# A change to a kernel

A Trainium2 kernel in raw Bass. Each change is traced through the code before it is run; then its result is given, and at the end why.

## The inputs

From the reference program:

~~~python
D_MODEL = 1024
BATCH = 1
SEQ = 1024
DEPTH = 2
DEC_BATCH = 8
DEC_SEQ = 16
PAST_LEN = 512
CHUNK = 64
Q_BLOCK = 128
HEAD_DIM = 64
N_HEADS = D_MODEL // 128
BR_W = N_HEADS * HEAD_DIM
H_A = N_HEADS
HD_A = HEAD_DIM
FORGET_BIAS = 3.0
H_B = N_HEADS
KV_B = max(1, N_HEADS // 4)
G_B = H_B // KV_B
HD_B = HEAD_DIM
WINDOW_B = 128
H_C = N_HEADS
NOPE_C = HEAD_DIM
ROPE_C = HEAD_DIM // 2
VHD_C = HEAD_DIM
Q_RANK = (3 * D_MODEL) // 8
KV_RANK = D_MODEL // 4
ROPE_THETA = 10000.0
LN_EPS = 1e-5
RMS_EPS = 1e-6
ALPHA = (2 * DEPTH) ** 0.25
BETA = (8 * DEPTH) ** -0.25
IN_SIZES = (BR_W, BR_W, BR_W, H_A, BR_W,
            H_B * HD_B, KV_B * HD_B, KV_B * HD_B, BR_W,
            Q_RANK, KV_RANK, ROPE_C, H_C * VHD_C,
            3 * D_MODEL)
IN_OFFSETS = tuple(int(o) for o in np.cumsum(IN_SIZES)[:-1])
N_IN = int(sum(IN_SIZES))
F32 = jnp.float32
kernel_name = 'hybrid_fox_swa_mla_streaming_step'
_drawn_inputs = setup_inputs
def setup_inputs(seed: int = 0) -> dict:
    key = jax.random.key(seed)
    ks = jax.random.split(key, 23)
    nrm = lambda k, shape, s: jax.random.normal(k, shape, F32) * s
    wb = min(WINDOW_B, PAST_LEN)
    return {
        'x_prompt': nrm(ks[0], (BATCH, SEQ, D_MODEL), 1.0),
        'x_sample': nrm(ks[1], (DEC_BATCH, DEC_SEQ, D_MODEL), 1.0),
        'cache_a_k': nrm(ks[2], (DEPTH, DEC_BATCH, PAST_LEN, H_A, HD_A), 1.0),
        'cache_a_v': nrm(ks[3], (DEPTH, DEC_BATCH, PAST_LEN, H_A, HD_A), 1.0),
        'cache_a_logf': jax.nn.log_sigmoid(FORGET_BIAS + nrm(ks[4], (DEPTH, DEC_BATCH, PAST_LEN, H_A), 1.0)),
        'cache_b_k': nrm(ks[5], (DEPTH, DEC_BATCH, wb, KV_B, HD_B), 1.0),
        'cache_b_v': nrm(ks[6], (DEPTH, DEC_BATCH, wb, KV_B, HD_B), 1.0),
        'cache_c_kv': nrm(ks[7], (DEPTH, DEC_BATCH, PAST_LEN, KV_RANK), 1.0),
        'cache_c_pe': nrm(ks[8], (DEPTH, DEC_BATCH, PAST_LEN, ROPE_C), 1.0),
        'ln_in_g': 1.0 + nrm(ks[9], (D_MODEL,), 0.02),
        'ln_in_b': nrm(ks[10], (D_MODEL,), 0.02),
        'w_in': nrm(ks[11], (DEPTH, D_MODEL, N_IN), D_MODEL ** -0.5),
        'b_f': FORGET_BIAS + nrm(ks[12], (DEPTH, H_A), 0.1),
        'w_uq': nrm(ks[13], (DEPTH, Q_RANK, H_C, NOPE_C + ROPE_C), Q_RANK ** -0.5),
        'w_uk': nrm(ks[14], (DEPTH, KV_RANK, H_C, NOPE_C), KV_RANK ** -0.5),
        'w_uv': nrm(ks[15], (DEPTH, KV_RANK, H_C, VHD_C), KV_RANK ** -0.5),
        'q_norm_g': 1.0 + nrm(ks[16], (DEPTH, Q_RANK), 0.02),
        'kv_norm_g': 1.0 + nrm(ks[17], (DEPTH, KV_RANK), 0.02),
        'sinks': nrm(ks[18], (DEPTH, H_B), 0.5),
        'w_br': nrm(ks[19], (DEPTH, 3, BR_W, D_MODEL), BETA * BR_W ** -0.5),
        'w_o': nrm(ks[20], (DEPTH, D_MODEL, D_MODEL), BETA * D_MODEL ** -0.5),
        'ln_g': 1.0 + nrm(ks[21], (DEPTH, D_MODEL), 0.02),
        'ln_b': nrm(ks[22], (DEPTH, D_MODEL), 0.02),
    }
def setup_inputs(seed=0):
    import zlib
    import numpy as np
    out = dict(_drawn_inputs(seed))
    spreads = {}
    factors = {'cache_a_k': 5.262,
     'cache_a_v': 4.029,
     'cache_a_logf': 8.0,
     'cache_c_kv': 8.0,
     'cache_c_pe': 8.0,
     'ln_in_g': 2.835,
     'ln_in_b': 2.719,
     'w_uq': 7.647,
     'w_uk': 8.0,
     'w_uv': 6.214,
     'q_norm_g': 8.0,
     'kv_norm_g': 2.956,
     'sinks': 29.176}
    for name, (base, spread) in spreads.items():
        noise = np.random.default_rng([zlib.crc32(name.encode()), seed]).standard_normal(out[name].shape)
        drawn = base * np.exp(spread * noise) if base else spread * noise
        out[name] = jnp.asarray(drawn.astype(out[name].dtype))
    for name, factor in factors.items():
        out[name] = (out[name] * factor).astype(out[name].dtype)
    return out
~~~

## The kernel

This version passes the check below. Parts that the changes do not touch are left out, as marked.

~~~python
from contextlib import ExitStack
import numpy as np
import concourse.bass as bass
from concourse import mybir
F32 = mybir.dt.float32
F32R = mybir.dt.float32r
BF16 = mybir.dt.bfloat16
ALU = mybir.AluOpType
ACT = mybir.ActivationFunctionType
AXX = mybir.AxisListType.X
ds = bass.ds
P = 128
D = 1024
DEPTH = 2
SEQ = 1024
NB, TS, PAST = 8, 16, 512
NT = SEQ // P + 1
PT = SEQ // P
TOK = NT * P
H, HD = 8, 64
BR = H * HD
KVB = 2
G = H // KVB
RP = 32
QR, KR = 384, 256
DC = HD + RP
# ... lines 27 to 30 left out
KT = D // P
# ... lines 32 to 34 left out
def host_constants():
# ... lines 36 to 46 left out
    qt = i % TS
# ... lines 48 to 63 left out
class Chain:
    def __init__(self, eng, sem, base=0):
        self.eng, self.sem, self.base, self.n = eng, sem, base, 0
    def link(self, ins):
        ins.then_inc(self.sem, 1)
        self.n += 1
        self.eng.wait_ge(self.sem, self.base + self.n)
class Phase:
    def __init__(self, nc, name):
        self.nc, self.name, self.ctx, self.sems = nc, name, ExitStack(), []
    def sb(self, name, shape, dt=F32):
        return self.ctx.enter_context(self.nc.sbuf_tensor(f"{self.name}_{name}", shape, dt))
    def ps(self, name, shape):
        return self.ctx.enter_context(self.nc.psum_tensor(f"{self.name}_{name}", shape, F32))
    def sem(self, name):
        s = self.nc.alloc_semaphore(f"{self.name}_{name}")
        self.sems.append(s)
        return s
    def ring(self, name, n):
        return [self.sem(f"{name}{i}") for i in range(n)]
    def end(self):
        self.nc.clear_and_free_semaphores(self.sems)
        self.nc.all_engine_barrier()
        self.ctx.close()
def rows(t):
    return slice(t * P, (t + 1) * P)
def load_constants(nc, C, T):
    ph = Phase(nc, "const")
# ... lines 92 to 94 left out
    with nc.Block() as block:
        @block.sync
        def _(sp):
            for to, of in ((C["ident"][:], T["c_ident"]), (C["tri"][:], T["c_tri"]),
                           (masks[:, 0:P], T["c_mask_a"]), (masks[:, P:3 * P], T["c_mask_b"]),
                           (masks[:, 3 * P:4 * P], T["c_mask_c"]), (masks[:, 4 * P:], T["c_mask_o"])):
                sp.dma_start(to, of).then_inc(loaded, 16)
            sp.wait_ge(loaded, 16 * 6)
        @block.vector
        def _(dve):
            nc.vector.memset(C["ones"][:], 1.0).then_inc(made, 1)
            nc.vector.memset(C["eps"][:, 0:1], LN_EPS).then_inc(made, 1)
            nc.vector.memset(C["eps"][:, 1:2], RMS_EPS).then_inc(made, 1)
            dve.wait_ge(loaded, 16 * 6)
            nc.vector.tensor_copy(C["ident16"][:], C["ident"][:]).then_inc(made, 1)
            nc.vector.tensor_copy(C["mask_a"][:], masks[:, 0:P]).then_inc(made, 1)
            nc.vector.tensor_copy(C["mask_b"][:], masks[:, P:3 * P]).then_inc(made, 1)
            nc.vector.tensor_copy(C["mask_c"][:], masks[:, 3 * P:4 * P]).then_inc(made, 1)
            nc.vector.tensor_copy(C["mask_o"][:], masks[:, 4 * P:]).then_inc(made, 1)
            dve.wait_ge(made, 8)
    ph.end()
def input_norm(nc, C, T):
    ph = Phase(nc, "norm")
# ... lines 118 to 122 left out
    gb_loaded, chain = ph.sem("gb_loaded"), ph.sem("chain")
# ... lines 124 to 127 left out
    with nc.Block() as block:
        @block.sync
        def _(sp):
            for t in range(NT):
                if t >= N:
                    sp.wait_ge(x_stored[t % N], 16 * (t // N))
                sp.dma_start(x[:, t % N, :], xin[rows(t)] if t < PT else xs).then_inc(x_loaded[t % N], 16)
        @block.scalar
        def _(act):
            def store(t):
                act.wait_ge(normed, t + 1)
                act.dma_start(xout[rows(t)] if t < PT else ys, x[:, t % N, :]).then_inc(x_stored[t % N], 16)
            act.dma_start(gb[:, 0, :], T["ln_in_g"].unsqueeze(0).to_broadcast([P, D])).then_inc(gb_loaded, 16)
            act.dma_start(gb[:, 1, :], T["ln_in_b"].unsqueeze(0).to_broadcast([P, D])).then_inc(gb_loaded, 16)
            for t in range(NT):
                act.wait_ge(var_ready, t + 1)
                nc.scalar.activation(mv[:, t % 2, 2:3], mv[:, t % 2, 1:2], ACT.Sqrt,
                                     bias=C["eps"][:, 0:1]).then_inc(std_ready, 1)
                if t >= 1:
                    store(t - 1)
            store(NT - 1)
            for s in range(N):
                act.wait_ge(x_stored[s], 16 * ((NT + N - 1 - s) // N))
        @block.vector
        def _(dve):
            ch = Chain(dve, chain)
            dve.wait_ge(gb_loaded, 32)
            for t in range(NT):
                dve.wait_ge(x_loaded[t % N], 16 * (t // N + 1))
                norm_rows(nc, dve, ch, x[:, t % N, :], gb, st, mv[:, t % 2, :], var_ready, std_ready, t, normed)
    ph.end()
def norm_rows(nc, dve, ch, x, gb, st, mv, var_ready, std_ready, t, normed):
# ... lines 160 to 166 left out
    nc.vector.tensor_tensor(x, x, gb[:, 1, :], ALU.add).then_inc(normed, 1)
# ... lines 168 to 176 left out
def projections(nc, C, T, S, l):
    ph = Phase(nc, "proj")
    xh, xl = C["xh"], C["xl"]
    raw = ph.sb("raw", [P, 4, 2, 512])
    wh = ph.sb("wh", [P, 2, KT, 512], F32R)
    wl = ph.sb("wl", [P, 2, KT, 512], F32R)
# ... lines 183 to 202 left out
    chain, achain = ph.sem("chain"), ph.sem("achain")
# ... lines 204 to 208 left out
    def load(eng, c, q):
        at = 0
        for col, w in CHUNKS[c][1]:
            eng.dma_start(raw[:, q, :, at:at + w], w_src[l, :, 2 * q:2 * q + 2, ds(col, w)]).then_inc(raw_loaded[q], 16)
            at += w
    with nc.Block() as block:
        @block.sync
        def _(sp):
            for t in range(NT):
                if t >= XA:
                    sp.wait_ge(x_taken, 2 * (t - XA + 1))
                src = T["y_prompt"][0][rows(t)] if t < PT else T["y_sample"].rearrange("b t d -> (b t) d")
                sp.dma_start(xrow[:, t % XA, :], src).then_inc(x_loaded[t % XA], 16)
            def load_ahead(c, q):
                sp.wait_ge(w_ready[(c - 1) % 2], KT * ((c - 1) // 2) + 2 * q + 2)
                load(sp, c, q)
            for q in range(4):
                load_ahead(1, q)
            for c in range(NCH):
                for t in range(NT):
                    sp.wait_ge(out_ready[c % 2], NT * (c // 2) + t + 1)
                    for a, b, to in STORES[CHUNKS[c][0]]:
                        sp.dma_start(to(T, S, l, t), out[:, t % 3, a:b]).then_inc(out_stored[t % 3], 16)
                    if t % 2 == 1 and c + 2 < NCH:
                        load_ahead(c + 2, t // 2)
            for j in range(3):
                sp.wait_ge(out_stored[j], 16 * (stores_before(NCH - 1, j) + 3 * len(STORES[CHUNKS[-1][0]])))
# ... lines 236 to 239 left out
        def split_hi(act, c, u, kt, w=512):
            act.wait_ge(raw_loaded[kt // 2], 16 * raw_loads(c))
            nc.scalar.activation(wh[:, u, kt, 0:w], raw[:, kt // 2, kt % 2, 0:w], ACT.Copy).then_inc(wh_made, 1)
        def split_lo(dve, c, u, kt, w=512):
            dve.wait_ge(wh_made, KT * c + kt + 1)
            nc.vector.tensor_tensor(wl[:, u, kt, 0:w], raw[:, kt // 2, kt % 2, 0:w],
                                    wh[:, u, kt, 0:w].bitcast(F32), ALU.subtract).then_inc(w_ready[u], 1)
        @block.tensor
        def _(pe):
            def turn(t):
                pe.wait_ge(x_loaded[t % XA], 16 * (t // XA + 1))
                for g in range(2):
# ... lines 252 to 254 left out
                    for j in range(4):
                        kt = 4 * g + j
# ... lines 257 to 259 left out
            def tile(k, u, w, t):
# ... lines 261 to 263 left out
                for kt in range(KT):
                    hi, lo = (m[:, kt, t * P:(t + 1) * P] for m in (xh, xl))
# ... lines 266 to 287 left out
        def _(act):
            def x_high(t):
                for g in range(2):
                    n = 2 * t + g
                    act.wait_ge(x_taken, n + 1)
                    nc.scalar.activation(xh[:, 4 * g:4 * g + 4, t * P:(t + 1) * P],
                                         acc[:, 4 + n % 4, :].rearrange("p (j n) -> p j n", j=4),
                                         ACT.Copy).then_inc(xh_made, 1)
# ... lines 296 to 299 left out
            act.dma_start(gq[:], T["q_norm_g"][ds(l, 1), :].to_broadcast([P, QR])).then_inc(tabs, 16)
            act.dma_start(gkv[:], T["kv_norm_g"][ds(l, 1), :].to_broadcast([P, KR])).then_inc(tabs, 16)
# ... lines 302 to 306 left out
            for c in range(NCH):
                kind, u = CHUNKS[c][0], c % 2
                for t in range(NT):
# ... lines 310 to 315 left out
                    if kind in ("aq", "ak", "av"):
                        nc.scalar.activation(out[:, j, :], bank, ACT.Copy,
                                             scale=HD ** -0.5 if kind == "aq" else 1.0).then_inc(out_ready[u], 1)
                    elif kind.startswith("silu"):
                        nc.scalar.activation(sig[:, j, :], bank, ACT.Sigmoid).then_inc(sig_ready, 1)
                    elif kind in ("cq_bk", "bv_ckv"):
                        lat = bank[:, 0:QR] if kind == "cq_bk" else bank[:, 128:128 + KR]
                        n = lat.shape[1]
                        nc.scalar.activation(sig[:, j, 0:n], lat, ACT.Square,
                                             accum_out=ss[:, j:j + 1]).then_inc(achain, 1)
                        n_ss += 1
                        act.wait_ge(achain, n_ss)
                        nc.scalar.activation(ss[:, j:j + 1], ss[:, j:j + 1], ACT.Sqrt, scale=1.0 / n,
                                             bias=C["eps"][:, 1:2]).then_inc(ss_ready, 1)
# ... lines 330 to 334 left out
        def _(dve):
            ch = Chain(dve, chain)
            def x_low(t):
                for g in range(2):
# ... lines 339 to 341 left out
                    nc.vector.tensor_tensor(xl[dst], acc[:, 4 + n % 4, :].rearrange("p (j n) -> p j n", j=4),
                                            xh[dst].bitcast(F32), ALU.subtract).then_inc(xl_made, 1)
# ... lines 344 to 349 left out
            for c in range(NCH):
                kind, u = CHUNKS[c][0], c % 2
                for t in range(NT):
# ... lines 353 to 356 left out
                    if kind.startswith("silu"):
                        n_sig += 1
                        dve.wait_ge(sig_ready, n_sig)
                        nc.vector.tensor_tensor(o, bank, sig[:, j, :], ALU.mult).then_inc(out_ready[u], 1)
                    elif kind == "bq":
# ... lines 362 to 364 left out
                        nc.vector.tensor_scalar(o, sig[:, j, :], HD ** -0.5, None, ALU.mult).then_inc(out_ready[u], 1)
# ... lines 366 to 373 left out
                    elif kind == "bv_ckv":
# ... lines 375 to 381 left out
                        ch.link(nc.vector.tensor_copy(C["forget"][:, t, :], bank[:, 416:424]))
                        rotate(nc, ch, tmp, heads_of(o[:, 384:416], 1), heads_of(bank[:, 384:416], 1), ropec[:, t, :])\
# ... lines 384 to 388 left out
    ph.end()
def heads_of(ap, heads):
    return ap.rearrange("p (h d) -> p h d", h=heads)
def rotate(nc, ch, tmp, out, x, table):
    _, heads, width = x.shape
    half = width // 2
    t3 = heads_of(tmp[:, 0:heads * width], heads)
    cos = table[:, 0:width].unsqueeze(1).to_broadcast([P, heads, width])
    s1 = table[:, width:width + half].unsqueeze(1).to_broadcast([P, heads, half])
    s2 = table[:, width + half:2 * width].unsqueeze(1).to_broadcast([P, heads, half])
    ch.link(nc.vector.tensor_tensor(out, x, cos, ALU.mult))
    ch.link(nc.vector.tensor_tensor(t3[:, :, 0:half], x[:, :, half:width], s1, ALU.mult))
    ch.link(nc.vector.tensor_tensor(t3[:, :, half:width], x[:, :, 0:half], s2, ALU.mult))
    return nc.vector.tensor_tensor(out, out, t3, ALU.add)
# ... lines 403 to 412 left out
STORES = {
    "aq": [(0, 512, _scratch("qa"))],
    "ak": [(0, 512, _tile_of("p_a_k", "s_a_k", *_HEADS))],
    "av": [(0, 512, _tile_of("p_a_v", "s_a_v", *_HEADS))],
    "silu_a": [(0, 512, _scratch("sg0"))],
    "bq": [(0, 512, _scratch("qb"))],
    "silu_b": [(0, 512, _scratch("sg1"))],
    "silu_c": [(0, 512, _scratch("sg2"))],
    "cq_bk": [(0, QR, _scratch("ql")), (QR, 512, _scratch("kb"))],
# ... lines 422 to 493 stand in the diff
    tmp = ph.sb("tmp", [P, 4 * RP])
    rope = ph.sb("rope", [P, NT, 2 * RP])
    tq, tk = ph.ps("tq", [P, 512]), ph.ps("tk", [P, 512])
    aq = ph.ps("aq", [P, 4, 512])
# ... lines 498 to 504 stand in the diff
    stored = ph.ring("stored", 2)
    HQ = H // 2
    ckv, cpe = T["p_c_kv"].rearrange("l b s r -> l (b s) r"), T["p_c_pe"].rearrange("l b s r -> l (b s) r")
    with nc.Block() as block:
        @block.sync
        def _(sp):
            def load(t):
                u = t % RS
                if t >= RS:
                    sp.wait_ge(t_made, t - RS + 1)
                    sp.wait_ge(k_out, t - RS + 1)
                sp.dma_start(ql[:, u, :], S["ql"][rows(t)]).then_inc(rows_loaded[u], 16)
                if t < PT:
# ... lines 518 to 526 stand in the diff
                sp.wait_ge(q_out, t + 1)
                sp.dma_start(S["qc"][rows(t)], qo[:, u].rearrange("p h d -> p (h d)")).then_inc(stored[u], 16)
                if t < PT:
                    sp.wait_ge(k_taken, t + 1)
                    sp.wait_ge(v_out, t + 1)
                    sp.dma_start(S["kc"][rows(t)], ko[:, u].rearrange("p h d -> p (h d)")).then_inc(stored[u], 16)
                    sp.dma_start(S["vc"][rows(t)], vo[:, u, :]).then_inc(stored[u], 16)
                if t + RS < NT:
# ... lines 535 to 578 stand in the diff
            act.dma_start(rope[:], T["c_rope_c"].rearrange("(t p) c -> p t c", p=P)).then_inc(rope_loaded, 16)
            act.dma_start(wk[:], T["w_uk"].rearrange("l (k p) h e -> l p k (h e)", p=P)[l]).then_inc(wkv_loaded, 16)
# ... lines 581 to 588 stand in the diff
                if t >= 2:
                    act.wait_ge(stored[u], 16 * stored_lat(t))
                nc.scalar.activation(qo[:, u, :, 0:HD].rearrange("p (g h) d -> p g h d", g=2),
                                     aq[:, 2 * u:2 * u + 2, 0:HQ * DC].rearrange("p g (h d) -> p g h d", h=HQ)[:, :, :, 0:HD],
                                     ACT.Copy, scale=SCALE_C).then_inc(q_taken, 1)
                if t + 1 < NT:
                    take_turned(t + 1)
                if t < PT:
                    act.wait_ge(kv_made, t + 1)
                    nc.scalar.activation(ko[:, u, :, 0:HD], heads_of(ak[:], H), ACT.Copy).then_inc(k_taken, 1)
# ... lines 599 to 613 stand in the diff
                for g in range(2):
                    x = aq[:, 2 * u + g, 0:HQ * DC].rearrange("p (h d) -> p h d", h=HQ)[:, :, HD:DC]
                    ins = rotate(nc, ch, tmp, qo[:, u, g * HQ:(g + 1) * HQ, HD:DC], x, rope[:, t, :])
                    if g == 0:
                        ch.link(ins)
                ins.then_inc(q_out, 1)
                if t < PT:
                    dve.wait_ge(kv_made, t + 1)
# ... lines 622 to 627 stand in the diff
UNITS = [(kind, pair) for kind in "abc" for pair in range(H // 2)]
SUBS = 2 * PT
ROWS = {"a": HD + 1, "b": HD, "c": DC}
def window(kind, a):
    return list(range(max(a - 1, 0), a + 1) if kind == "b" else range(a + 1))
def copied_groups(kind, a):
    n = len(window(kind, a))
    return [list(range(n))[g:g + 4] for g in range(0, n, 4)]
def preparations(n):
    kind = UNITS[n][0]
# ... lines 638 to 663 left out
def prompt_attention(nc, C, T, S, l):
    ph = Phase(nc, "att")
    order = attention_order()
    EM = DC
    qt, kt = ph.sb("qt", [EM, 2, 2, SEQ]), ph.sb("kt", [EM, 2, 2, SEQ])
# ... lines 669 to 682 left out
    ones_ready, extra_ready, chain = ph.sem("ones_ready"), ph.sem("extra_ready"), ph.sem("chain")
# ... lines 684 to 714 left out
    with nc.Block() as block:
        @block.sync
        def _(sp):
# ... lines 718 to 755 left out
            sp.dma_start(sink[:], T["sinks"][ds(l, 1), :].to_broadcast([P, H])).then_inc(sink_loaded, 16)
            load_gate(0, 1)
            load_vs(1)
            for what, n, *of in order:
# ... lines 760 to 771 left out
                elif what == "back" and of[0] % 4 == 3:
# ... lines 773 to 775 left out
                    sp.wait_ge(o_ready, PT * n + of[0] + 1)
# ... lines 777 to 786 left out
        def _(pool):
            for i in range(0, RING, 2):
                nc.gpsimd.memset(row[:, i, :, HD:HD + 1], 1.0).then_inc(ones_ready, 1)
            for n in range(len(UNITS)):
                for half in range(2):
                    k = slice(4 * half, 4 * half + 4)
                    pool.wait_ge(gw_loaded, 16 * (2 * n + half + 1))
                    if n >= 2:
                        pool.wait_ge(g_made, NT * (n - 1))
                    hi, lo = gwh[:, n % 2, k], gwl[:, n % 2, k]
                    nc.gpsimd.tensor_copy(hi, graw[:]).then_inc(gw_hi, 1)
                    pool.wait_ge(gw_hi, 2 * n + half + 1)
                    nc.gpsimd.tensor_tensor(lo, graw[:], hi.bitcast(F32), ALU.subtract).then_inc(gw_lo, 1)
        @block.tensor
        def _(pe):
# ... lines 802 to 865 left out
            def fill(n, t):
# ... lines 867 to 870 left out
                for k in range(KT):
                    hi, lo = (x[:, k, rows(t)] for x in (xh, xl))
# ... lines 873 to 884 left out
        def _(act):
# ... lines 886 to 896 left out
            def turn(n, m):
                if len(groups["turn", n, m]) == 2:
                    g = groups["turn", n, m][0]
                    act.wait_ge(tr_made, g + 1)
                    nc.scalar.activation(pt[:, m % 2, 0:512], tr[:, g % 2, :], ACT.Copy).then_inc(tr_taken[g % 2], 1)
            def fill(n, t):
# ... lines 903 to 906 left out
                nc.scalar.activation(gout[:, t % 3, :], gacc[:, 0:GW], ACT.Tanh, scale=0.5).then_inc(g_taken, 1)
# ... lines 908 to 917 left out
        def _(dve):
            ch = Chain(dve, chain)
# ... lines 920 to 979 left out
def stream_attention(nc, C, T, S, l):
    ph = Phase(nc, "str")
    U, UC, KB, NK = 2, 3, PAST // P, PAST
    ka, va = ph.sb("ka", [P, U, 4, NK]), ph.sb("va", [P, U, KB, BR])
    kc, pct = ph.sb("kc", [P, UC, KB, KR]), ph.sb("pct", [RP, UC, NK])
    kb, vb = ph.sb("kb", [P, NB, P]), ph.sb("vb", [P, NB, P])
# ... lines 986 to 994 left out
    wkt, wv = ph.sb("wkt", [P, 4, KR]), ph.sb("wv", [P, KR // P, BR])
    lf, lfo = ph.sb("lf", [P, KB, 2, NB, H]), ph.sb("lfo", [P, 2, NB * H])
    win = ph.sb("win", [P, 3 * P + P + 4 * P])
# ... lines 998 to 1012 left out
        ph.sem(n) for n in ("const_f", "const_c", "sel_loaded", "gate_ab", "gate_c", "sink_loaded"))
# ... lines 1014 to 1016 left out
        ph.sem(n) for n in ("zeroed", "lf_ready", "sel_ready", "lfo_ready", "sink_set"))
# ... lines 1018 to 1024 left out
    chain, end_made, res_ready, stored, early_loaded = (
        ph.sem(n) for n in ("chain", "end_made", "res_ready", "stored", "early_loaded"))
# ... lines 1027 to 1037 left out
    with nc.Block() as block:
# ... lines 1039 to 1100 left out
        def _(pool):
            nc.gpsimd.memset(qxa[:], 0.0).then_inc(zeroed, 1)
            nc.gpsimd.memset(qxb[:], 0.0).then_inc(zeroed, 1)
            nc.gpsimd.memset(win[:, 0:3 * P], 0.0).then_inc(zeroed, 1)
            nc.gpsimd.memset(win[:, 4 * P:], 1.0).then_inc(zeroed, 1)
            nc.gpsimd.tensor_copy(win[:, 3 * P:4 * P], C["tri"][:]).then_inc(zeroed, 1)
            pool.wait_ge(const_f, 16 * (KB + 2))
            nc.gpsimd.tensor_copy(lf[:, :, 1], lf[:, :, 0]).then_inc(lf_ready, 1)
            pool.wait_ge(sel_loaded, 32)
            nc.gpsimd.tensor_copy(selr[:], sel[:]).then_inc(sel_ready, 1)
        @block.tensor
        def _(pe):
# ... lines 1113 to 1137 left out
                nc.tensor.matmul(ssa[:, NK:NK + P], lf[:, k].rearrange("p r b h -> p (r b h)"), C["ones"][:],
                                 start=k == 0, stop=False)
# ... lines 1140 to 1158 left out
            def scores_a(n):
# ... lines 1160 to 1163 left out
                cols = slice(n * TS, (n + 1) * TS)
# ... lines 1165 to 1182 left out
            def scores_c(n):
# ... lines 1184 to 1187 left out
                cols = slice(n * TS, (n + 1) * TS)
# ... lines 1189 to 1281 left out
        def _(act):
# ... lines 1283 to 1322 left out
            for r, sem in ((0, gate_ab), (1, gate_ab)):
                for h in range(H):
                    name, tile, cols = (("sg0", sga, slice(h // 2 * P, h // 2 * P + P)),
# ... lines 1326 to 1348 left out
        def _(dve):
            ch = Chain(dve, chain)
# ... lines 1351 to 1353 left out
            for r in range(2):
                ins = nc.vector.tensor_tensor(
# ... lines 1356 to 1364 left out
            def low(cols, bank):
# ... lines 1366 to 1440 left out
            nc.vector.tensor_tensor(res[:], ssa[:, 0:BR], sgc[:], ALU.mult).then_inc(res_ready, 1)
    ph.end()
EARLY = 6
# ... lines 1444 to 1447 left out
def up_projection(nc, C, T, S, l):
    ph = Phase(nc, "up")
    KB = 3 * BR // P
    wh = ph.sb("wh", [P, KB, D], F32R)
    wl = ph.sb("wl", [P, KB, D], F32R)
    raw = ph.sb("raw", [P, 3, D])
# ... lines 1454 to 1467 left out
    up_made, up_taken, chain = ph.sem("up_made"), ph.sem("up_taken"), ph.sem("chain")
    stored = ph.ring("stored", 2)
# ... lines 1470 to 1473 left out
    with nc.Block() as block:
# ... lines 1475 to 1500 left out
        def _(pe):
# ... lines 1502 to 1513 left out
            for t in range(NT):
                u = t % 2
                pe.wait_ge(bl_made, 3 * (t + 1))
                for n in range(3):
                    for half in range(2):
# ... lines 1519 to 1525 left out
                        cols = slice(512 * half, 512 * half + 512)
# ... lines 1527 to 1533 left out
        def _(act):
            def turned(t):
                for g in range(3):
                    n = 3 * t + g
                    act.wait_ge(tr_made, n + 1)
                    nc.scalar.activation(bh[:, t % 2, 4 * g:4 * g + 4, :].rearrange("p k n -> p (k n)"), tr[:, n % 2, :],
                                         ACT.Copy).then_inc(bh_made, 1)
            turned(0)
            for k in range(KB):
                if k >= EARLY:
                    act.wait_ge(raw_loaded[(k - EARLY) % 3], 16 * ((k - EARLY) // 3 + 1))
                nc.scalar.activation(wh[:, k, :], raw_tile(k), ACT.Copy).then_inc(wh_made, 1)
            for t in range(NT):
                if t + 1 < NT:
                    turned(t + 1)
                act.wait_ge(up_taken, 6 * (t + 1))
                act.dma_start(S["mix"][rows(t)], mix[:, t % 2, :]).then_inc(stored[t % 2], 16)
            for s in range(2):
                act.wait_ge(stored[s], 16 * ((NT + 1 - s) // 2))
        @block.vector
        def _(dve):
            ch = Chain(dve, chain)
            def turned(t, branches):
                for g in branches:
                    n = 3 * t + g
                    dve.wait_ge(bh_made, n + 1)
                    nc.vector.tensor_tensor(bl[:, t % 2, 4 * g:4 * g + 4, :].rearrange("p k n -> p (k n)"), tr[:, n % 2, :],
                                            bh[:, t % 2, 4 * g:4 * g + 4, :].bitcast(F32).rearrange("p k n -> p (k n)"),
                                            ALU.subtract).then_inc(bl_made, 1)
# ... lines 1563 to 1567 left out
            for t in range(NT):
                u = t % 2
                dve.wait_ge(gates_loaded[u], 16 * (t // 2 + 1))
                if t >= 2:
                    dve.wait_ge(stored[u], 16 * (t // 2))
                for n in range(3):
                    for half in range(2):
# ... lines 1575 to 1577 left out
                        cols = slice(512 * half, 512 * half + 512)
# ... lines 1579 to 1587 left out
                        nc.vector.tensor_tensor(mix[:, u, cols], mix[:, u, cols], tmp[:], ALU.add).then_inc(up_taken, 1)
    ph.end()
def output_projection(nc, C, T, S, l):
    ph = Phase(nc, "out")
    wh = ph.sb("wh", [P, KT, D], F32R)
    wl = ph.sb("wl", [P, KT, D], F32R)
    raw = ph.sb("raw", [P, KT - EARLY, D])
# ... lines 1595 to 1608 left out
    y_made, y_taken, chain = ph.sem("y_made"), ph.sem("y_taken"), ph.sem("chain")
# ... lines 1610 to 1615 left out
    with nc.Block() as block:
        @block.sync
        def _(sp):
            def load_mix(t):
                if t >= 2:
                    sp.wait_ge(tr_made, 2 * (t - 1))
                sp.dma_start(mix[:, t % 2, :], S["mix"][rows(t)]).then_inc(mix_loaded[t % 2], 16)
            def load_x(t):
                if t >= 3:
                    sp.wait_ge(x_stored[t % 3], 16 * (t // 3))
                sp.dma_start(x[:, t % 3, :], x_rows(t)).then_inc(x_loaded[t % 3], 16)
            load_mix(0)
            for k in range(EARLY, KT):
                sp.dma_start(raw_tile(k), w_src[:, k, :]).then_inc(raw_loaded, 16)
            load_mix(1)
            load_x(0)
            sp.dma_start(gb[:, 0, :], T["ln_g"][ds(l, 1), :].to_broadcast([P, D])).then_inc(gb_loaded, 16)
            sp.dma_start(gb[:, 1, :], T["ln_b"][ds(l, 1), :].to_broadcast([P, D])).then_inc(gb_loaded, 16)
            for t in range(1, NT):
                if t + 1 < NT:
                    load_mix(t + 1)
                load_x(t)
        @block.tensor
        def _(pe):
# ... lines 1640 to 1652 left out
            for t in range(NT):
                u = t % 2
                pe.wait_ge(ml_made, 2 * (t + 1))
                for half in range(2):
# ... lines 1657 to 1661 left out
                    cols = slice(512 * half, 512 * half + 512)
# ... lines 1663 to 1670 left out
        def _(act):
            def turned(t):
                for g in range(2):
                    n = 2 * t + g
                    act.wait_ge(tr_made, n + 1)
                    nc.scalar.activation(mh[:, t % 2, 4 * g:4 * g + 4, :].rearrange("p k n -> p (k n)"), tr[:, n % 2, :],
                                         ACT.Copy, scale=0.5).then_inc(mh_made, 1)
# ... lines 1678 to 1681 left out
            for k in range(KT):
                if k == EARLY:
                    act.wait_ge(raw_loaded, 16 * (KT - EARLY))
                nc.scalar.activation(wh[:, k, :], raw_tile(k), ACT.Copy).then_inc(wh_made, 1)
            for t in range(NT):
# ... lines 1687 to 1689 left out
                nc.scalar.activation(mv[:, t % 2, 2:3], mv[:, t % 2, 1:2], ACT.Sqrt,
                                     bias=C["eps"][:, 0:1]).then_inc(std_ready, 1)
# ... lines 1692 to 1697 left out
        def _(dve):
            ch = Chain(dve, chain)
            def turned(t):
                for g in range(2):
                    n = 2 * t + g
                    dve.wait_ge(mh_made, n + 1)
                    nc.vector.scalar_tensor_tensor(
                        out=ml[:, t % 2, 4 * g:4 * g + 4, :].rearrange("p k n -> p (k n)"), in0=tr[:, n % 2, :], scalar=0.5,
                        in1=mh[:, t % 2, 4 * g:4 * g + 4, :].bitcast(F32).rearrange("p k n -> p (k n)"),
                        op0=ALU.mult, op1=ALU.subtract).then_inc(ml_made, 1)
# ... lines 1708 to 1713 left out
            for t in range(NT):
# ... lines 1715 to 1717 left out
                for half in range(2):
# ... lines 1719 to 1721 left out
                    cols = slice(512 * half, 512 * half + 512)
                    nc.vector.scalar_tensor_tensor(out=xt[:, cols], in0=xt[:, cols], scalar=ALPHA,
                                                   in1=acc[:, 2 * u + half, :], op0=ALU.mult, op1=ALU.add)\
                        .then_inc(y_taken, 1)
                dve.wait_ge(y_taken, 2 * (t + 1))
                norm_rows(nc, dve, ch, xt, gb, st, mv[:, u, :], var_ready, std_ready, t, normed)
    ph.end()
_INS = ["x_prompt", "x_sample", "cache_a_k", "cache_a_v", "cache_a_logf", "cache_b_k", "cache_b_v",
        "cache_c_kv", "cache_c_pe", "ln_in_g", "ln_in_b", "w_in", "b_f", "w_uq", "w_uk", "w_uv",
        "q_norm_g", "kv_norm_g", "sinks", "w_br", "w_o", "ln_g", "ln_b"]
_OUTS = [("y_prompt", (1, SEQ, D)), ("y_sample", (NB, TS, D)),
         ("p_a_k", (DEPTH, 1, SEQ, H, HD)), ("p_a_v", (DEPTH, 1, SEQ, H, HD)), ("p_a_logf", (DEPTH, 1, SEQ, H)),
         ("p_b_k", (DEPTH, 1, P, KVB, HD)), ("p_b_v", (DEPTH, 1, P, KVB, HD)),
         ("p_c_kv", (DEPTH, 1, SEQ, KR)), ("p_c_pe", (DEPTH, 1, SEQ, RP)),
         ("s_a_k", (DEPTH, NB, TS, H, HD)), ("s_a_v", (DEPTH, NB, TS, H, HD)), ("s_a_logf", (DEPTH, NB, TS, H)),
         ("s_b_k", (DEPTH, NB, P, KVB, HD)), ("s_b_v", (DEPTH, NB, P, KVB, HD)),
         ("s_c_kv", (DEPTH, NB, TS, KR)), ("s_c_pe", (DEPTH, NB, TS, RP))]
_SCRATCH = [("gates", 3 * D), ("qa", BR), ("qb", BR), ("sg0", BR), ("sg1", BR), ("sg2", BR), ("ql", QR),
            ("kb", KVB * HD), ("vb", KVB * HD), ("qc", H * DC), ("kc", H * DC), ("vc", BR),
            ("br0", BR), ("br1", BR), ("br2", BR), ("mix", D)]
def build(nc, T):
    S = {name: nc.dram_tensor(f"scratch_{name}", (TOK, w), F32, kind="Internal").ap() for name, w in _SCRATCH}
    with ExitStack() as ctx:
        def keep(name, shape, dt=F32):
            return ctx.enter_context(nc.sbuf_tensor(f"keep_{name}", shape, dt))
        C = {"ident": keep("ident", [P, P]), "tri": keep("tri", [P, P]), "ident16": keep("ident16", [P, P], BF16),
             "mask_a": keep("mask_a", [P, P], BF16), "mask_b": keep("mask_b", [P, 2 * P], BF16),
             "mask_c": keep("mask_c", [P, P], BF16),
             "mask_o": keep("mask_o", [P, TS], BF16),
             "ones": keep("ones", [P, P]), "eps": keep("eps", [P, 2]),
             "forget": keep("forget", [P, NT, H]), "fsum": keep("fsum", [P, PT, H])}
        load_constants(nc, C, T)
        input_norm(nc, C, T)
        with nc.Fori(0, DEPTH) as l:
# ... lines 1756 to 1762 stand in the diff
                C["early"] = early
                stream_attention(nc, C, T, S, l)
                up_projection(nc, C, T, S, l)
                output_projection(nc, C, T, S, l)
def kernel(**inputs):
    import concourse.bacc as _bacc
    from concourse.bass_utils import run_bass_kernel_spmd as _run
    nc = _bacc.Bacc("TRN2", target_bir_lowering=False, num_devices=1)
    arrays, T = {}, {}
    given = {name: inputs[name] for name in _INS}
# ... lines 1773 to 1784 left out
        T[name] = nc.dram_tensor(f"in_{name}", a.shape, mybir.dt.from_np(a.dtype), kind="ExternalInput").ap()
    for name, shape in _OUTS:
        T[name] = nc.dram_tensor(f"out_{name}", shape, F32, kind="ExternalOutput").ap()
# ... lines 1788 to 1790 left out
~~~

## The check

Each version is built for the chip and then run in the instruction-level simulator with its race detector on. The run must end, and the outputs must be finite and agree with the reference within bounds. A version can fail by a data race, a semaphore race, a deadlock, NaN or inf, wrong values, a read of memory that it has not written, or a refusal by the build. The simulator fills memory that was never written with NaN and refuses most reads of bytes that still belong to an earlier tile.

## Change 1, to the kernel above

~~~diff
--- before.py
+++ after.py
@@ -422,72 +422,21 @@
     "bv_ckv": [(0, 128, _scratch("vb")), (128, 128 + KR, _tile_of("p_c_kv", "s_c_kv", *_FLAT)),
                (384, 416, _tile_of("p_c_pe", "s_c_pe", *_FLAT))],
 }
-def forget_sums(nc, C, T, S, l):
-    ph = Phase(nc, "fsum")
-    z = C["forget"]
-    bf = ph.sb("bf", [P, H])
-    e = ph.sb("e", [P, NT, H])
-    low = ph.sb("low", [P, NT, H])
-    sums = ph.ps("sums", [P, PT, H])
-    bf_loaded, chain, abs_ready, log_ready = (ph.sem(n) for n in ("bf_loaded", "chain", "abs_ready", "log_ready"))
-    achain, logf_ready, sums_ready, sums_kept, stored = (
-        ph.sem(n) for n in ("achain", "logf_ready", "sums_ready", "sums_kept", "stored"))
-    with nc.Block() as block:
-        @block.sync
-        def _(sp):
-            sp.dma_start(bf[:], T["b_f"][ds(l, 1), :].to_broadcast([P, H])).then_inc(bf_loaded, 16)
-            win = ("l b s h d -> l b s (h d)")
-            for name, of in (("k", S["kb"]), ("v", S["vb"])):
-                sp.dma_start(T[f"p_b_{name}"].rearrange(win)[l, 0], of[(PT - 1) * P:PT * P]).then_inc(stored, 16)
-                sp.dma_start(T[f"s_b_{name}"].rearrange(win)[l, :, 0:P - TS],
-                             T[f"cache_b_{name}"].rearrange(win)[l, :, TS:P]).then_inc(stored, 16)
-                sp.dma_start(T[f"s_b_{name}"].rearrange(win)[l, :, P - TS:P],
-                             of[PT * P:TOK].rearrange("(b t) c -> b t c", b=NB)).then_inc(stored, 16)
-            sp.wait_ge(logf_ready, 1)
-            sp.dma_start(T["p_a_logf"][l, 0].rearrange("(t p) h -> p t h", p=P), z[:, 0:PT, :]).then_inc(stored, 16)
-            sp.dma_start(T["s_a_logf"].rearrange("l b s h -> l (b s) h")[l], z[:, PT, :]).then_inc(stored, 16)
-            sp.wait_ge(stored, 16 * 8)
-        @block.vector
-        def _(dve):
-            ch = Chain(dve, chain)
-            dve.wait_ge(bf_loaded, 16)
-            ch.link(nc.vector.tensor_tensor(z[:], z[:], bf[:].unsqueeze(1).to_broadcast([P, NT, H]), ALU.add))
-            nc.vector.scalar_tensor_tensor(out=e[:], in0=z[:], scalar=-1.0, in1=z[:],
-                                           op0=ALU.mult, op1=ALU.max).then_inc(abs_ready, 1)
-            ch.link(nc.vector.tensor_scalar(low[:], z[:], 0.0, None, ALU.min))
-            dve.wait_ge(log_ready, 1)
-            nc.vector.tensor_tensor(z[:], low[:], e[:], ALU.subtract).then_inc(logf_ready, 1)
-            dve.wait_ge(sums_ready, 1)
-            nc.vector.tensor_copy(C["fsum"][:], sums[:]).then_inc(sums_kept, 1)
-            dve.wait_ge(sums_kept, 1)
-        @block.scalar
-        def _(act):
-            act.wait_ge(abs_ready, 1)
-            nc.scalar.activation(e[:], e[:], ACT.Exp, scale=-1.0).then_inc(achain, 1)
-            act.wait_ge(achain, 1)
-            nc.scalar.activation(e[:], e[:], ACT.Ln, bias=C["ones"][:, 0:1]).then_inc(log_ready, 1)
-        @block.tensor
-        def _(pe):
-            pe.wait_ge(logf_ready, 1)
-            nc.tensor.matmul(sums[:], C["tri"][:], z[:, 0:PT, :], start=True, stop=False)
-            for t in range(PT - 1):
-                n = PT - 1 - t
-                mm = nc.tensor.matmul(sums[:, t + 1:PT, :], C["ones"][:],
-                                      z[:, t:t + 1, :].to_broadcast([P, n, H]),
-                                      start=False, stop=t == PT - 2)
-            mm.then_inc(sums_ready, 1)
-    ph.end()
 def latent_keys(nc, C, T, S, l):
     ph = Phase(nc, "lat")
-    wq = ph.sb("wq", [P, QR // P, H * DC])
-    wk = ph.sb("wk", [P, KR // P, BR])
-    wv = ph.sb("wv", [P, KR // P, BR])
+    KQ, KK = QR // P, KR // P
+    wq, wqh, wql = ph.sb("wq", [P, KQ, H * DC]), ph.sb("wqh", [P, KQ, H * DC], F32R), ph.sb("wql", [P, KQ, H * DC], F32R)
+    wk, wv = ph.sb("wk", [P, KK, BR]), ph.sb("wv", [P, KK, BR])
+    wkh, wkl = ph.sb("wkh", [P, KK, BR], F32R), ph.sb("wkl", [P, KK, BR], F32R)
+    wvh, wvl = ph.sb("wvh", [P, KK, BR], F32R), ph.sb("wvl", [P, KK, BR], F32R)
+    z = C["forget"]
+    bf, e, low = ph.sb("bf", [P, H]), ph.sb("e", [P, NT, H]), ph.sb("low", [P, NT, H])
     RS = 4
     ql = ph.sb("ql", [P, RS, QR])
     kl = ph.sb("kl", [P, RS, KR])
     pe_rows = ph.sb("pe_rows", [P, RS, RP])
-    qt = ph.sb("qt", [P, QR // P, P])
-    kt = ph.sb("kt", [P, KR // P, P])
+    qth, qtl = ph.sb("qth", [P, 2, KQ, P], F32R), ph.sb("qtl", [P, 2, KQ, P], F32R)
+    kth, ktl = ph.sb("kth", [P, 2, KK, P], F32R), ph.sb("ktl", [P, 2, KK, P], F32R)
     qo = ph.sb("qo", [P, 2, H, DC])
     ko = ph.sb("ko", [P, 2, H, DC])
     vo = ph.sb("vo", [P, 2, BR])
@@ -498,7 +447,13 @@
     ak, av = ph.ps("ak", [P, 512]), ph.ps("av", [P, 512])
     wq_loaded, wkv_loaded, rope_loaded, chain = (ph.sem(n) for n in ("wq_loaded", "wkv_loaded", "rope_loaded", "chain"))
     rows_loaded = ph.ring("rows_loaded", RS)
-    t_made, qt_ready, kt_ready = ph.sem("t_made"), ph.sem("qt_ready"), ph.sem("kt_ready")
+    t_made, qh_made, ql_made = ph.sem("t_made"), ph.sem("qh_made"), ph.sem("ql_made")
+    kh_made, kl_made, w_hi, w_lo = ph.sem("kh_made"), ph.sem("kl_made"), ph.sem("w_hi"), ph.sem("w_lo")
+    bf_loaded, abs_ready, log_ready, achain = (ph.sem(n) for n in ("bf_loaded", "abs_ready", "log_ready", "achain"))
+    logf_ready, sums_made, sums_kept, f_stored = (ph.sem(n) for n in ("logf_ready", "sums_made", "sums_kept", "f_stored"))
+    sums = tk[:, KR:KR + PT * H].rearrange("p (t h) -> p t h", h=H)
+    splits = [(wq[:, k, :], wqh[:, k, :], wql[:, k, :]) for k in range(KQ)] + \
+        [(w[:, k, :], hi[:, k, :], lo[:, k, :]) for w, hi, lo in ((wk, wkh, wkl), (wv, wvh, wvl)) for k in range(KK)]
     q_made, kv_made = ph.sem("q_made"), ph.sem("kv_made")
     q_taken, q_out, k_taken, k_out, v_out = (
         ph.sem(n) for n in ("q_taken", "q_out", "k_taken", "k_out", "v_out"))
@@ -518,9 +473,20 @@
                     sp.dma_start(kl[:, u, :], ckv[l, t * P:(t + 1) * P]).then_inc(rows_loaded[u], 16)
                     sp.dma_start(pe_rows[:, u, :], cpe[l, t * P:(t + 1) * P]).then_inc(rows_loaded[u], 16)
             load(0)
+            sp.dma_start(bf[:], T["b_f"][ds(l, 1), :].to_broadcast([P, H])).then_inc(bf_loaded, 16)
             sp.dma_start(wq[:], T["w_uq"].rearrange("l (k p) h e -> l p k (h e)", p=P)[l]).then_inc(wq_loaded, 16)
             for t in range(1, RS):
                 load(t)
+            win = ("l b s h d -> l b s (h d)")
+            for name, of in (("k", S["kb"]), ("v", S["vb"])):
+                sp.dma_start(T[f"p_b_{name}"].rearrange(win)[l, 0], of[(PT - 1) * P:PT * P]).then_inc(f_stored, 16)
+                sp.dma_start(T[f"s_b_{name}"].rearrange(win)[l, :, 0:P - TS],
+                             T[f"cache_b_{name}"].rearrange(win)[l, :, TS:P]).then_inc(f_stored, 16)
+                sp.dma_start(T[f"s_b_{name}"].rearrange(win)[l, :, P - TS:P],
+                             of[PT * P:TOK].rearrange("(b t) c -> b t c", b=NB)).then_inc(f_stored, 16)
+            sp.wait_ge(logf_ready, 1)
+            sp.dma_start(T["p_a_logf"][l, 0].rearrange("(t p) h -> p t h", p=P), z[:, 0:PT, :]).then_inc(f_stored, 16)
+            sp.dma_start(T["s_a_logf"].rearrange("l b s h -> l (b s) h")[l], z[:, PT, :]).then_inc(f_stored, 16)
             for t in range(NT):
                 u = t % 2
                 sp.wait_ge(q_taken, t + 1)
@@ -535,44 +501,62 @@
                     load(t + RS)
             sp.wait_ge(stored[0], 16 * (3 * PT // 2 + 1))
             sp.wait_ge(stored[1], 16 * (3 * PT // 2))
+            sp.wait_ge(f_stored, 16 * 8)
         @block.tensor
         def _(pe):
             def turn(t):
                 u = t % RS
                 pe.wait_ge(rows_loaded[u], 48 * (t // RS + 1) if t < PT else 48 * (t // RS) + 16)
                 if t >= 1:
-                    pe.wait_ge(qt_ready, t)
-                    pe.wait_ge(kt_ready, t)
+                    pe.wait_ge(ql_made, t)
+                    pe.wait_ge(kl_made, t)
                 for k in range(QR // P):
                     mm = nc.tensor.transpose(tq[:, k * P:(k + 1) * P], ql[:, u, k * P:(k + 1) * P], C["ident"][:])
                 if t < PT:
                     for k in range(KR // P):
                         mm = nc.tensor.transpose(tk[:, k * P:(k + 1) * P], kl[:, u, k * P:(k + 1) * P], C["ident"][:])
                 mm.then_inc(t_made, 1)
+            def products(to, hi, lo, wh, wl, n):
+                for k in range(n):
+                    nc.tensor.matmul(to, hi[:, k, :], wh[:, k], start=k == 0, stop=False)
+                    nc.tensor.matmul(to, hi[:, k, :], wl[:, k], start=False, stop=False)
+                    mm = nc.tensor.matmul(to, lo[:, k, :], wh[:, k], start=False, stop=k == n - 1)
+                return mm
+            def forget_sums():
+                pe.wait_ge(logf_ready, 1)
+                nc.tensor.matmul(sums, C["tri"][:], z[:, 0:PT, :], start=True, stop=False)
+                for t in range(PT - 1):
+                    n = PT - 1 - t
+                    mm = nc.tensor.matmul(sums[:, t + 1:PT, :], C["ones"][:], z[:, t:t + 1, :].to_broadcast([P, n, H]),
+                                          start=False, stop=t == PT - 2)
+                mm.then_inc(sums_made, 1)
             turn(0)
-            pe.wait_ge(wq_loaded, 16)
             for t in range(NT):
-                pe.wait_ge(qt_ready, t + 1)
+                u = t % 2
+                if t == 0:
+                    pe.wait_ge(w_lo, KQ)
+                if t == 2:
+                    pe.wait_ge(kl_made, 2)
+                    forget_sums()
+                pe.wait_ge(ql_made, t + 1)
                 if t >= 2:
                     pe.wait_ge(q_taken, t - 1)
                     pe.wait_ge(q_out, t - 1)
                 for g in range(2):
-                    for k in range(QR // P):
-                        mm = nc.tensor.matmul(aq[:, 2 * (t % 2) + g, 0:HQ * DC], qt[:, k, :], wq[:, k, g * HQ * DC:(g + 1) * HQ * DC],
-                                              start=k == 0, stop=k == QR // P - 1)
+                    cols = slice(g * HQ * DC, (g + 1) * HQ * DC)
+                    mm = products(aq[:, 2 * u + g, 0:HQ * DC], qth[:, u], qtl[:, u], wqh[:, :, cols], wql[:, :, cols], KQ)
                 mm.then_inc(q_made, 1)
                 if t + 1 < NT:
                     turn(t + 1)
                 if t < PT:
                     if t == 0:
-                        pe.wait_ge(wkv_loaded, 32)
-                    pe.wait_ge(kt_ready, t + 1)
+                        pe.wait_ge(w_lo, KQ + 2 * KK)
+                    pe.wait_ge(kl_made, t + 1)
                     if t >= 1:
                         pe.wait_ge(k_taken, t)
                         pe.wait_ge(v_out, t)
-                    for w, a in ((wk, ak), (wv, av)):
-                        for k in range(KR // P):
-                            mm = nc.tensor.matmul(a[:], kt[:, k, :], w[:, k, :], start=k == 0, stop=k == KR // P - 1)
+                    products(ak[:], kth[:, u], ktl[:, u], wkh, wkl, KK)
+                    mm = products(av[:], kth[:, u], ktl[:, u], wvh, wvl, KK)
                     mm.then_inc(kv_made, 1)
         @block.scalar
         def _(act):
@@ -581,8 +565,20 @@
             act.dma_start(wv[:], T["w_uv"].rearrange("l (k p) h e -> l p k (h e)", p=P)[l]).then_inc(wkv_loaded, 16)
             def take_turned(t):
                 act.wait_ge(t_made, t + 1)
-                nc.scalar.activation(qt[:], tq[:, 0:QR].rearrange("p (k n) -> p k n", n=P), ACT.Copy).then_inc(qt_ready, 1)
+                nc.scalar.activation(qth[:, t % 2], tq[:, 0:QR].rearrange("p (k n) -> p k n", n=P), ACT.Copy).then_inc(qh_made, 1)
+                if t < PT:
+                    nc.scalar.activation(kth[:, t % 2], tk[:, 0:KR].rearrange("p (k n) -> p k n", n=P), ACT.Copy)\
+                        .then_inc(kh_made, 1)
             take_turned(0)
+            act.wait_ge(wq_loaded, 16)
+            for i, (raw, hi, lo) in enumerate(splits):
+                if i == KQ:
+                    act.wait_ge(wkv_loaded, 32)
+                nc.scalar.activation(hi, raw, ACT.Copy).then_inc(w_hi, 1)
+            act.wait_ge(abs_ready, 1)
+            nc.scalar.activation(e[:], e[:], ACT.Exp, scale=-1.0).then_inc(achain, 1)
+            act.wait_ge(achain, 1)
+            nc.scalar.activation(e[:], e[:], ACT.Ln, bias=C["ones"][:, 0:1]).then_inc(log_ready, 1)
             for t in range(NT):
                 u = t % 2
                 act.wait_ge(q_made, t + 1)
@@ -599,15 +595,34 @@
         @block.vector
         def _(dve):
             ch = Chain(dve, chain)
+            def low_turned(t):
+                dve.wait_ge(qh_made, t + 1)
+                nc.vector.tensor_tensor(qtl[:, t % 2], tq[:, 0:QR].rearrange("p (k n) -> p k n", n=P),
+                                        qth[:, t % 2].bitcast(F32), ALU.subtract).then_inc(ql_made, 1)
+                if t < PT:
+                    dve.wait_ge(kh_made, t + 1)
+                    nc.vector.tensor_tensor(ktl[:, t % 2], tk[:, 0:KR].rearrange("p (k n) -> p k n", n=P),
+                                            kth[:, t % 2].bitcast(F32), ALU.subtract).then_inc(kl_made, 1)
+            dve.wait_ge(bf_loaded, 16)
+            ch.link(nc.vector.tensor_tensor(z[:], z[:], bf[:].unsqueeze(1).to_broadcast([P, NT, H]), ALU.add))
+            nc.vector.scalar_tensor_tensor(out=e[:], in0=z[:], scalar=-1.0, in1=z[:],
+                                           op0=ALU.mult, op1=ALU.max).then_inc(abs_ready, 1)
+            ch.link(nc.vector.tensor_scalar(low[:], z[:], 0.0, None, ALU.min))
+            low_turned(0)
+            for i, (raw, hi, lo) in enumerate(splits):
+                dve.wait_ge(w_hi, i + 1)
+                nc.vector.tensor_tensor(lo, raw, hi.bitcast(F32), ALU.subtract).then_inc(w_lo, 1)
+            dve.wait_ge(log_ready, 1)
+            nc.vector.tensor_tensor(z[:], low[:], e[:], ALU.subtract).then_inc(logf_ready, 1)
             dve.wait_ge(rope_loaded, 16)
             ch.link(nc.vector.tensor_scalar(rope[:], rope[:], SCALE_C, None, ALU.mult))
             for t in range(NT):
                 u = t % 2
-                if t < PT:
-                    dve.wait_ge(t_made, t + 1)
-                    if t >= 1:
-                        dve.wait_ge(kv_made, t)
-                    nc.vector.tensor_copy(kt[:], tk[:, 0:KR].rearrange("p (k n) -> p k n", n=P)).then_inc(kt_ready, 1)
+                if t == 2:
+                    dve.wait_ge(sums_made, 1)
+                    nc.vector.tensor_copy(C["fsum"][:], sums).then_inc(sums_kept, 1)
+                if t + 1 < NT:
+                    low_turned(t + 1)
                 dve.wait_ge(q_taken, t + 1)
                 if t >= 2:
                     dve.wait_ge(stored[u], 16 * stored_lat(t))
@@ -622,6 +637,7 @@
                     nc.vector.tensor_copy(ko[:, u, :, HD:DC],
                                           pe_rows[:, t % RS, :].unsqueeze(1).to_broadcast([P, H, RP])).then_inc(k_out, 1)
                     nc.vector.tensor_copy(vo[:, u, :], av[:]).then_inc(v_out, 1)
+            dve.wait_ge(sums_kept, 1)
     ph.end()
 def stored_lat(t):
     return 3 * (t // 2)
@@ -1756,7 +1772,6 @@
             with nc.sbuf_tensor("keep_xh", [P, KT, TOK], F32R) as xh, nc.sbuf_tensor("keep_xl", [P, KT, TOK], F32R) as xl:
                 C["xh"], C["xl"] = xh, xl
                 projections(nc, C, T, S, l)
-                forget_sums(nc, C, T, S, l)
                 latent_keys(nc, C, T, S, l)
                 prompt_attention(nc, C, T, S, l)
             with nc.sbuf_tensor("early", [P, EARLY, D], F32) as early:
~~~

### Trace

1. The hunks, in order.
 - `forget_sums` is removed as a phase. Its `bf`, `e`, `low` and window stores move into `latent_keys`. The weights gain F32R hi/lo pairs (`wqh`/`wql`, `wkh`/`wkl`, `wvh`/`wvl`). `qt`/`kt` become two-slot `qth`/`qtl`, `kth`/`ktl`.
 - New semaphores appear. `sums` becomes columns 256:320 of the PSUM tile `tk`.
 - SP: loads `bf`, sends six window stores and two logf stores on `f_stored`, and waits for 128 at the end.
 - PE: `turn` waits on `ql_made`/`kl_made`; three-product matmuls; `forget_sums()` at t == 2.
 - ACT: hi halves, weight splits, Exp and Ln.
 - DVE: the gate arithmetic, low halves, weight low halves and the `sums` copy at t == 2.
 - The call to `forget_sums` is dropped from the layer loop.

2. Does SBUF hold it? Per partition: `xh`+`xl` 73,728; constants about 3,400; wq trio 27,648; six k/v weight tiles 24,576; row rings 10,752; turned tiles 10,240; outputs 16,384; the rest under 4,000. That is about 170 KB, well under the roughly 208 KiB the Trainium skill gives as usable. PSUM: tq 1, tk 1, aq 4, ak 1, av 1 = 8 banks, exactly full, which is why `sums` lives in `tk`.

3. Start-up. PE `turn(0)` waits 48 on `rows_loaded[0]`, then `t_made` = 1. ACT `take_turned(0)` gives `qh_made` and `kh_made` = 1. DVE passes `bf_loaded`, adds the bias under `ch.link`, raises `abs_ready`, links `low`, and `low_turned(0)` gives `ql_made` = `kl_made` = 1. ACT makes seven splits (3 + 2 + 2), DVE follows to `w_lo` = 7. PE waits `KQ` = 3 and then `KQ + 2 * KK` = 7; both values are reached.

4. Gate arithmetic. `e` is written by DVE before `abs_ready`; Exp, then `achain`, then Ln with bias 1, then `log_ready`. DVE writes `z` from `low` and `e`, then `logf_ready`. `low` precedes that by its link. SP's logf stores and PE both wait `logf_ready`, and the phase end waits eight `f_stored` (6 + 2). The window stores read `S["kb"]`/`S["vb"]`, which the projection phase's final `out_stored` waits cover. Numerically this is the removed phase's sequence.

5. Is a turned slot overwritten too early? ACT's write of `qth[:, t % 2]` needs `t_made` = t+1. `turn(t)` stands after the q products of t-1 and the kv products of t-2 in the PE stream. Matmuls complete in program order, so tile t-2 has been consumed. For t = 8, `turn(8)` needs `kl_made` 8, the total produced by t = 0..7. The low halves have the same protection.

6. Could the stream lock? DVE at t = 0 runs `low_turned(1)`, needing `qh_made` 2, which ACT issues after `q_taken` 1, which needs `q_made` 1; that needs only tile 0. PE at t = 2 needs `logf_ready`, long since given, and earlier counts. DVE at t = 2 waits `sums_made` 1, which PE raises before needing anything from DVE's t = 2 trip. `low_turned(3)` needs ACT's `take_turned(3)`, after `q_made` 3, after `turn(3)`; none of these waits for DVE's t = 2. The last trip t = 8 has no turn. No cycle.

7. Operands. Hi halves are written as F32R by ACT, low halves as F32R by DVE with `hi.bitcast(F32)`; each subtract has one PSUM input at most. Widths are 384 and 512 columns, each within a bank. Three products keep the result near fp32, the scheme other phases use.

8. `sums` accumulation in `tk`. The first matmul has `start=True` and covers all 64 columns; the rest add. The start clears bits of the whole bank but leaves data, so transposed columns 0:256 survive. No transpose stands between the group's matmuls on PE. Values are right.

9. Bank `tk` against other engines: what orders `forget_sums()` after the readers of `turn(2)`? PE at t = 1 issues `turn(2)` (`t_made` = 3), then kv products, then at t = 2 `pe.wait_ge(kl_made, 2)`. That count was already required by `turn(2)` itself (`pe.wait_ge(kl_made, t)` with t = 2). Tile 2's readers are ACT's `kth[:, 0]` copy from `tk[:, 0:KR]` and DVE's `ktl` subtract, which raise `kh_made` and `kl_made` to 3. PE does not wait for 3 until `pe.wait_ge(ql_made, t + 1)`, after the sums, and that names `ql_made` only. The kv products of t = 1 wait only `k_taken` 1 and `v_out` 1, both from trip 0.

10. So matmuls writing `tk[:, 256:320]` and ACT and DVE reads of `tk[:, 0:256]` for tile 2 have no semaphore between them. The bytes are disjoint, but all 128 partitions of one bank are involved. The Trainium skill's PSUM page states that a TensorE write and a ScalarE or VectorE read of one bank and quadrant at once collide, disjoint columns included, and that guarding goes by bank.

11. A second gap: DVE at t = 2 copies `sums` after `sums_made`. PE then runs the q products and `turn(3)`, which writes `tk[:, 0:256]`. `turn(3)` waits `ql_made` 3 and `kl_made` 3, both raised by DVE in trip 1, before the copy. `sums_kept` is waited on only by DVE. The PE write and DVE read of the same bank are again unordered. The work between gives slack of a few microseconds in the first case, less in the second, as DVE still has the trip-1 rotation and copies to do; that is timing, not order.

12. Remaining places: `C["fsum"]` is written before the final `dve.wait_ge(sums_kept, 1)`, and the `load(t + RS)` waits are unchanged. Both hold.

13. Weighing: arithmetic, counts, space and progress close. What stands is the bank of `tk`, shared by `sums` and the transposes with a wait one short at t = 2 and no wait on the `sums` copy before `turn(3)`. The byte ranges do not overlap, so a check by bytes alone would let it through; a check by bank would meet the first gap when tile 2 is turned. The forecast is an unordered PSUM bank access.

Verdict before the run: it fails with a data race (chance of passing: 40 in 100).

### Result

The version failed with a data race.

~~~text
PsumBankConflict: PSUM bank conflict (core 0): Activation READ(lat_tk) and the earlier PE WRITE(lat_tk) both use PSUM bank 1, partitions 0-31, and nothing orders them: the earlier instruction is PE instruction #2095 and engine Activation is only synchronized with PE instructions through #2079.
Prior Instruction I-3554 :  PE Matmult out=[dt.float32@lat_tk_set+280:[[512, 128], [1, 40]]] in=[dt.float32@keep_forget_set+16:[[72, 128], [0, 5], [1, 8]], dt.float32@keep_ones_set:[[128, 128], [1, 128]]] start_tensor_calc=False stop_tensor_calc=False tile_size=(128, 128) tile_position=(0, 0) 
Current Instruction I-3878 : ACT Activation out=[dt.float32r@lat_kth_set:[[512, 128], [1, 256]]] in=[dt.float32@lat_tk_set:[[512, 128], [1, 256]], 0, 1, 0] func=ActivationFunctionType.Copy  update:S[lat_kh_made]++1
~~~

## Trying a fix

Step 10 found it. PE #2095 writes `tk` columns 280 to 319, the sums matmul of inner t = 2; Activation, reading tile 2 into `kth` slot 0, is synchronized through #2079, by count `turn(2)`'s last transpose. `kl_made` must reach 3. Step 11's missing `sums_kept` wait is mended too.

~~~diff
--- before.py
+++ after.py
@@ -537,5 +537,5 @@
                     pe.wait_ge(w_lo, KQ)
                 if t == 2:
-                    pe.wait_ge(kl_made, 2)
+                    pe.wait_ge(kl_made, 3)
                     forget_sums()
                 pe.wait_ge(ql_made, t + 1)
@@ -547,4 +547,6 @@
                     mm = products(aq[:, 2 * u + g, 0:HQ * DC], qth[:, u], qtl[:, u], wqh[:, :, cols], wql[:, :, cols], KQ)
                 mm.then_inc(q_made, 1)
+                if t == 2:
+                    pe.wait_ge(sums_kept, 1)
                 if t + 1 < NT:
                     turn(t + 1)
~~~

`kl_made` 3 follows the DVE subtract of tile 2, which itself waits for `kh_made` 3, so both readers precede the sums. `sums_kept` 1 puts the copy before `turn(3)`. Both counts come from DVE work that needs only PE's trips 0 and 1 and `sums_made`, so neither wait should lock. What remains is a fault hidden behind the first, in left-out lines or in the numbers. Chance of passing: 88 in 100.

The patched version passed the check.

The pass confirms both added waits together, with the race detector on; the `sums_kept` wait was not tried alone, and the patched version was not run on a chip. The fault is cured rather than hidden. Given up are two overlaps on the bank of `tk`: the sums with tile 2's readers, and `turn(3)` with the copy to `C["fsum"]`. The second wait could equally stand inside `turn` at t = 3.

## Why change 1 failed

The rule is the Trainium skill's PSUM page: a TensorE write and a ScalarE or VectorE access need an order when they share a bank and quadrant, disjoint columns included. Before the change the sums had their own phase and PSUM tile, closed by `ph.end()`. A chip is exposed too: by that page, an overlap raises `PSUM_COLLISION` and mostly gives the reader wrong data. Whether the two overlap in time was not run.

The trace in hindsight. The forecast was right. Step 9 decided it, and step 10 supplied the bank rule.

Step 9's phrase "wait only `k_taken` 1 and `v_out` 1" is false. Those kv products also wait `pe.wait_ge(kl_made, t + 1)`, which is 2. That still does not cover tile 2, so the finding stands.

Step 11's second gap is real in the failing code and closed in the patched version, which waits `sums_kept` before `turn(3)`. The message does not report it. Step 11's "a few microseconds" is a guess. The result settles step 13's doubt: the check goes by bank, although the byte ranges are disjoint.

To carry over. When a change places a second result in spare columns of a PSUM tile that other engines read, check that the new write is ordered against every other engine's access to that bank and quadrant, counting the turn already issued ahead, and that the next write there is ordered after the result's own copy.
